# A change to a kernel

A Trainium2 kernel in raw Bass. Each change is traced through the code before it is run; then its result is given, and at the end why.

## The inputs

From the reference program:

~~~python
D_MODEL = 1024
BATCH = 1
SEQ = 256
DEPTH = 2
HEAD_DIM = 64
MIX_WIDTH = D_MODEL
DIFF_WIDTH = MIX_WIDTH // 2
DIFF_HEADS = DIFF_WIDTH // (2 * HEAD_DIM)
SWA_WIDTH = MIX_WIDTH - DIFF_WIDTH
SWA_Q_HEADS = SWA_WIDTH // HEAD_DIM
SWA_KV_HEADS = 2
SWA_GROUP = SWA_Q_HEADS // SWA_KV_HEADS
WINDOW = 128
BLOCK = 128
D_FF = ((8 * D_MODEL // 3 + 127) // 128) * 128
ROPE_THETA = 10000.0
ALPHA = (2.0 * DEPTH) ** 0.25
BETA = (8.0 * DEPTH) ** -0.25
LN_EPS = 1e-5
RMS_EPS = 1e-5
DQ = DIFF_HEADS * 2 * HEAD_DIM
DK = DIFF_HEADS * 2 * HEAD_DIM
DV = DIFF_HEADS * 2 * HEAD_DIM
SQ = SWA_Q_HEADS * HEAD_DIM
SK = SWA_KV_HEADS * HEAD_DIM
SV = SWA_KV_HEADS * HEAD_DIM
IN_COLS = DQ + DK + DV + SQ + SK + SV
CHUNK = 64
D_A = D_MODEL // 2
S5_H = 16
S5_G = D_A // S5_H
S5_P = 64
DT_MIN = 1e-3
DT_MAX = 1e-1
D_B = D_MODEL - D_A
POOL_WINDOWS = (2, 4, 8, 16)
POOL_GROUPS = len(POOL_WINDOWS)
POOL_C = D_B // POOL_GROUPS
SB_HEADS = 16
SB_HEAD_DIM = D_MODEL // SB_HEADS
TOP_K = 2
def setup_inputs(seed=0):
    out = dict(first_inputs(seed))
    for name, value in second_inputs(seed + 1).items():
        if name != "x":
            out[name + "_2"] = value
    return out
def setup_inputs(seed=0):
    import zlib
    import numpy as np
    out = dict(_drawn_inputs(seed))
    spreads = {}
    factors = {'swa_sink': 8.0,
     's5_lambda_re_2': 8.0,
     's5_b_im_2': 2.894,
     's5_c_re_2': 2.69,
     's5_c_im_2': 3.368,
     'ln_ffn_g_2': 3.963}
    for name, (base, spread) in spreads.items():
        noise = np.random.default_rng([zlib.crc32(name.encode()), seed]).standard_normal(out[name].shape)
        drawn = base * np.exp(spread * noise) if base else spread * noise
        out[name] = jnp.asarray(drawn.astype(out[name].dtype))
    for name, factor in factors.items():
        out[name] = (out[name] * factor).astype(out[name].dtype)
    return out
~~~

## The kernel

This version passes the check below. Parts that the changes do not touch are left out, as marked.

~~~python
import math
from contextlib import ExitStack, contextmanager
import numpy as np
import concourse.bass as bass
from concourse import mybir
ALU = mybir.AluOpType
ACT = mybir.ActivationFunctionType
F32 = mybir.dt.float32
F32R = mybir.dt.float32r
I32 = mybir.dt.int32
AX_X = mybir.AxisListType.X
P = 128
T = 256
TT = T // P
D = 1024
KD = D // P
# ... lines 17 to 19 left out
FF_STEPS = D_FF // HALF
UNIT = 2048
RAW = 6
# ... lines 23 to 25 left out
HD = 64
# ... lines 27 to 35 left out
FF_PEELED = 3
FF_ROUNDS = (FF_STEPS - 2 - FF_PEELED) // 2
# ... lines 38 to 50 left out
STREAM_AT = 17536
# ... lines 52 to 58 left out
SLOTS = 64
# ... lines 60 to 74 left out
XT_LO_AT = STREAM_AT + 4 * (2 * RAW * UNIT + TT * D + KD * T)
HT_AT = XT_LO_AT + 4 * (KD * T + 2 * TT * HALF)
GATE_AT = XT_LO_AT + 4 * KD * T
X_AT = STREAM_AT + 4 * 2 * RAW * UNIT
C_FREQ, C_TIME, C_PAR, C_END = 0, 32, 96, 98
class Tally:
    def __init__(self, engine):
        self.engine, self.n, self.term = engine, {}, {}
    def __call__(self, sem, k=1):
        self.n[id(sem)] = self.n.get(id(sem), 0) + k
        return self.n[id(sem)] + self.term.get(id(sem), 0)
    def ahead(self, sem, k):
        return self.n.get(id(sem), 0) + k + self.term.get(id(sem), 0)
    @contextmanager
    def loop(self, rounds, per_round):
        start = {id(s): self.n.get(id(s), 0) for s, _ in per_round}
        before = dict(self.n)
        with self.engine.Fori(0, rounds) as i:
            self.term = {id(s): i * k for s, k in per_round}
            yield i
        for s, k in per_round:
            assert self.n.get(id(s), 0) - start[id(s)] == k, (s, k, self.n.get(id(s), 0) - start[id(s)])
            self.n[id(s)] = start[id(s)] + rounds * k
        for key, n in self.n.items():
            assert key in start or n == before.get(key), "a semaphore waited for, but not named"
        self.term = {}
def program(nc, a, out):
    with ExitStack() as ctx:
        def sb(name, shape, dt=F32):
            return ctx.enter_context(nc.sbuf_tensor(name, shape, dt))
        def bank(name):
            return ctx.enter_context(nc.psum_tensor(name, [P, 512], F32))
        def sem(name):
            return ctx.enter_context(nc.semaphore(name))
        extra = sb("extra", [P, 2 * UNIT])
        raw = [sb(f"raw{i}", [P, UNIT]) for i in range(RAW)]
        hi = [sb(f"w_hi{i}", [P, UNIT], F32R) for i in range(RAW)]
        x = sb("x_rows", [P, TT, D])
        xt_hi = sb("xt_hi", [P, KD, T], F32R)
        xt_lo = sb("xt_lo", [P, KD, T], F32R)
        gate_h = sb("gate_h", [P, 2, TT, HALF])
        gate_act, h = gate_h[:, 0], gate_h[:, 1]
        ht_hi = sb("ht_hi", [P, 2, T], F32R)
        ht_lo = sb("ht_lo", [P, 2, T], F32R)
        ln_gb = sb("ln_gb", [P, 2, D])
        ident_first = sb("ident", [P, P])
        stats = sb("stats", [P, TT, 2, 6])
        moments = sb("moments", [P, TT, 2])
        rstd = sb("rstd", [P, TT, 1])
        minus_half = sb("minus_half", [P, 4])
        cst = sb("cst", [P, C_END])
        masks = sb("masks", [P, 2 * TT * HD + TT * T])
        rope = masks[:, 0:2 * TT * HD].rearrange("p (a t d) -> p a t d", a=2, t=TT)
        swa_mask = masks[:, 2 * TT * HD:2 * TT * HD + TT * T].rearrange("p (t c) -> p t c", t=TT)
        causal = sb("causal", [P, P + 1])
        gates = sb("gates", [P, TT, N_EXPERTS])
        small = sb("small", [P, 320])
        params = sb("params", [P, 1064])
        pool_w = sb("pool_w", [P, 4, P])
        rw_hi = sb("rw_hi", [P, KD, N_EXPERTS], F32R)
        rw_lo = sb("rw_lo", [P, KD, N_EXPERTS], F32R)
        before = sb("before", [P, N_EXPERTS, N_EXPERTS])
        half_pi = sb("half_pi", [P, 1])
        position = sb("position", [P, TT], I32)
        work = nc.alloc_sbuf_tensor_at("work", [P, 14336], F32, offset=WORK_AT)
        slot_mem = nc.alloc_sbuf_tensor_at("slot_mem", [P, 13600], F32R, offset=WORK_AT)
        lo = [nc.alloc_sbuf_tensor_at(f"w_lo{i}", [P, UNIT], F32R, offset=STREAM_AT + 4 * UNIT * i) for i in range(RAW)]
        late = [nc.alloc_sbuf_tensor_at(f"late{i}", [P, UNIT], F32, offset=STREAM_AT + 4 * UNIT * (RAW + i))
                for i in range(RAW)]
        pooled_t = nc.alloc_sbuf_tensor_at("pooled_t", [P, 4, T], F32, offset=XT_LO_AT)
        pool_rows = nc.alloc_sbuf_tensor_at("pool_rows", [P, TT, 512], F32, offset=HT_AT)
        x_low = nc.alloc_sbuf_tensor_at("x_low", [P, TT, D], F32R, offset=X_AT)
        ye_mem = nc.alloc_sbuf_tensor_at("ye_mem", [P, 2048], F32R, offset=GATE_AT)
        overflow = sb("overflow", [P, 1], I32)
        late_far = sb("late_far", [P, P + 2], F32R)
        ident_r = nc.alloc_sbuf_tensor_at("ident_r", [P, P], F32R, offset=IDENT_AT)
        ident = ident_r[:, :].bitcast(F32)
        swa_far = nc.alloc_sbuf_tensor_at("swa_far", [P, TT, T], F32R, offset=MASKS_AT + 8 * TT * HD)
        causal_far = nc.alloc_sbuf_tensor_at("causal_far", [P, P + 2], F32R, offset=CAUSAL_AT)
        y_pair, h_pair = ([ctx.enter_context(nc.psum_tensor(name, [P, TT, 512], F32)) for name in names]
                          for names in (("y0", "y1"), ("hh",)))
# ... lines 156 to 163 stand in the diff
        unit_used = sem("unit_used")
        const_loaded = sem("const_loaded")
        const_made = sem("const_made")
        before_made = sem("before_made")
        ident_made = sem("ident_made")
        masks_ready = sem("masks_ready")
        gb_loaded = sem("gb_loaded")
        x_loaded = [sem(f"x_loaded{t}") for t in range(TT)]
# ... lines 172 to 177 stand in the diff
        ht_lo_ready = sem("ht_lo_ready")
        var_ready = sem("var_ready")
        rstd_ready = sem("rstd_ready")
        x_ready = sem("x_ready")
        x_turned = sem("x_turned")
        xt_hi_ready = sem("xt_hi_ready")
        xt_lo_ready = sem("xt_lo_ready")
        tile_taken = sem("tile_taken")
        dve_link = sem("dve_link")
# ... lines 187 to 202 left out
        pt_ready = sem("pt_ready")
# ... lines 204 to 273 left out
        ye_high = [sem(f"ye_high{l}") for l in range(DEPTH)]
        he_ready = [sem(f"he_ready{l}") for l in range(DEPTH)]
        he_turned = [sem(f"he_turned{l}") for l in range(DEPTH)]
        turned_ready = [sem(f"turned_ready{l}") for l in range(DEPTH)]
        down_done = [sem(f"down_done{l}") for l in range(DEPTH)]
        x_turned_again = [sem(f"x_turned_again{l}") for l in range(DEPTH)]
        xt_again = [sem(f"xt_again{l}") for l in range(DEPTH)]
        ye_ready = [sem(f"ye_ready{l}") for l in range(DEPTH)]
# ... lines 282 to 287 stand in the diff
            ring.append([])
            for r in range(MOE_RING):
                a0, a1 = ((q + 2 * (r // 2) + k) % RAW + RAW * (r % 2) for k in range(2))
                if (q + 2 * (r // 2)) % RAW == RAW - 1:
                    a0, a1 = ((RAW - 1, RAW), (2 * RAW - 1, 0))[r % 2]
                ring[l].append(nc.alloc_sbuf_tensor_at(f"wide{l}_{r}", [P, 2 * UNIT], F32, offset=STREAM_AT + 4 * UNIT * a0)
                               if a1 == a0 + 1 else (both[a0], both[a1]))
# ... lines 295 to 298 left out
        def halves(slot):
            return (slot[0][:, :], slot[1][:, :]) if isinstance(slot, tuple) else (slot[:, 0:UNIT], slot[:, UNIT:2 * UNIT])
# ... lines 301 to 303 left out
        def _(sp):
            def units(at):
                return a["units"][bass.ds(at, 1)].rearrange("o p c -> (o p) c")
            def load_split(q, row):
                sp.dma_start(raw[q % RAW][:, :], a["units"][row]).then_inc(unit_loaded[q % RAW], 32)
            for q in range(RAW):
# ... lines 310 to 312 left out
            def load_wide(l, k, parts=range(2)):
                b = moe_buffer(0, k)
                slot, row = wide[l][b], a["pairs"][l * PAIRS * EXPERT_UNITS + k]
                if isinstance(slot, tuple) or len(parts) == 1:
                    for part in parts:
                        sp.dma_start(halves(slot)[part], row[:, part * UNIT:(part + 1) * UNIT]).then_inc(moe_loaded[b], 16)
                else:
                    sp.dma_start(slot[:, :], row).then_inc(moe_loaded[b], 32)
            def load_experts(l):
                q = BEFORE_MOE[l]
                for part in range(2):
                    sp.wait_ge(unit_used, q - 5 + part)
                    for k in (2, 3):
                        load_wide(l, k, (part,))
                for k, free in ((4, q - 2), (5, q - 2), (6, q - 1), (7, q), (8, q)):
                    sp.wait_ge(unit_used, free)
# ... lines 329 to 332 left out
            def load_rounds(first, last):
                with sp.Fori(0, last - first) as i:
                    for s in range(RAW):
                        sp.wait_ge(unit_used, (i + first - 1) * RAW + s + 1)
                        sp.dma_start(raw[s][:, :], units((i + first) * RAW + s)).then_inc(unit_loaded[s], 32)
            rounds = BEFORE_MOE[0] // RAW
# ... lines 339 to 341 left out
            for q in range(rounds * RAW, BEFORE_MOE[0]):
# ... lines 343 to 345 left out
                sp.wait_ge(unit_used, q - RAW + 1)
                load_split(q, q)
            load_experts(0)
            for q in range(BEFORE_MOE[0], BEFORE_MOE[1]):
# ... lines 350 to 357 left out
                else:
                    sp.wait_ge(unit_used, q - RAW + 1)
# ... lines 360 to 387 left out
        wt2 = carve(work, 2048, 2, 2, 3 * P)
# ... lines 389 to 393 left out
        after = carve(work, 8192 + 8 * ROW, 2, ROW)
# ... lines 395 to 458 left out
        turned = carve(work, 6144, 4, 2 * SLOTS)
# ... lines 460 to 473 left out
        def _(pool):
# ... lines 475 to 478 left out
            def load(dst, src, to=const_loaded):
                pool.dma_start(dst, src, allow_slow_non_contiguous=True).then_inc(to, 16)
# ... lines 481 to 491 left out
            pool.wait_ge(unit_loaded[2], 32)
# ... lines 493 to 579 left out
        def _(pe):
            seen = Tally(pe)
            n = [0]
            def unit(k):
                s = n[0] % RAW
                n[0] += 1
                pe.wait_ge(lo_ready, seen(lo_ready))
                return [w[s][:, :].rearrange("p (k c) -> p k c", k=k) for w in (hi, lo)]
            def xt_part(k, t):
                return xt_hi[:, k, t * P:(t + 1) * P], xt_lo[:, k, t * P:(t + 1) * P]
            def four(dst, w, u, t, meanwhile=None, first=None, last=None, meanwhile_at=3):
                first, last = u == 0 if first is None else first, u == 1 if last is None else last
                for k in range(4):
                    if meanwhile is not None and k == meanwhile_at:
                        meanwhile()
                    mm = mm3(pe, dst, xt_part(4 * u + k, t), (w[0][:, k], w[1][:, k]), first and k == 0, last and k == 3)
# ... lines 596 to 601 left out
            def turn_x(t, ready=x_ready):
                if ready is None and t == 1:
                    pe.wait_ge(x_loaded[1], 16)
                for b in range(2):
                    if ready is not None:
                        pe.wait_ge(ready, seen(ready))
                    turn_block(t, b, b, x)
            def turn_pair(r, get):
# ... lines 610 to 616 left out
            def first_tile(banks, half=None, second=lambda: turn_x(1)):
                w = []
                for u in range(2):
                    w.append(unit(4))
                    pe.wait_ge(xt_lo_ready, seen(xt_lo_ready))
                    mm = four(banks[0][:, :], w[u], u, 0, second if u == 1 else None)
                if half is not None:
                    mm.then_inc(half, 1)
                for u in range(2):
                    pe.wait_ge(xt_lo_ready, seen(xt_lo_ready))
                    four(banks[1][:, :], w[u], u, 1).then_inc(unit_used, 1)
            def tile(banks, half=None, middle=None, between=None, late=None):
                for u in range(2):
                    if u == 1 and middle is not None:
                        middle()
                    w = unit(4)
                    for t in range(TT):
                        if u == 0 and t == 1 and between is not None:
                            between()
                        if u == 1 and t == 1 and late is not None:
                            late()
                        mm = four(banks[t][:, :], w, u, t)
# ... lines 639 to 644 stand in the diff
                    for k in range(KD):
                        mm = mm3(pe, banks[t][:, 0:256], xt_part(k, t), (w[0][:, k], w[1][:, k]), k == 0, k == KD - 1)
                mm.then_inc(unit_used, 1)
            def output(halves, cols):
                w = []
                def part(t, at):
                    h_, c = divmod(at, 2)
                    if t == 0:
                        w.append(unit(4))
                    mm = four(y_bank[t][cols[c]][:, :], w[at], halves[h_], t, first=h_ == 0, last=h_ == 1)
                    if t == 1:
                        mm.then_inc(unit_used, 1)
# ... lines 657 to 664 left out
            def turn_h(p=False, tiles=TT):
                if p:
                    pe.wait_ge(p_loaded, seen(p_loaded, 16))
                else:
                    pe.wait_ge(h_ready, seen(h_ready, tiles))
# ... lines 670 to 673 left out
                mm.then_inc(h_turned, 1)
            def turn_half(t, bank_):
                pe.wait_ge(h_ready, seen(h_ready))
                for k in range(2):
                    mm = pe.transpose(bank_[:, k * P:(k + 1) * P], h[:, t, k * P:(k + 1) * P], ident[:, :])
                mm.then_inc(h_turned, 1)
            def half_down(w, t, c, first, last):
                for k in range(2):
                    left = ht_hi[:, k, t * P:(t + 1) * P], ht_lo[:, k, t * P:(t + 1) * P]
# ... lines 683 to 685 left out
            def down(first, last):
                w = unit(2)
                pe.wait_ge(ht_lo_ready, seen(ht_lo_ready))
                for t in range(TT):
                    for c in range(2):
                        mm = half_down(w, t, c, first, last)
                        if t == 0 and last:
                            mm.then_inc(y_half, 1)
                mm.then_inc(unit_used, 1)
# ... lines 695 to 716 left out
                    for q in range(4):
                        mm = pe.transpose(turn_bank[1][:, q * P:(q + 1) * P],
                                          b_w[:, ri, q].rearrange("p k f -> p (k f)"), ident[:, :])
                    mm.then_inc(win_turned, 1)
            def gated(ready, beside=None):
                peeled = FF_PEELED if beside is None else FF_STEPS - 2
                def step(j):
                    if beside is not None:
# ... lines 725 to 730 stand in the diff
                    down(j == 1, False)
                    if beside is not None:
                        beside(j, 2)
                    turn_h()
                first_tile(h_bank, half=first_half, second=lambda: turn_x(1, ready=ready))
# ... lines 736 to 742 stand in the diff
                else:
                    beside(FF_STEPS - 1, 0)
                gate_up = []
                for u in range(2):
                    gate_up.append(unit(4))
                    mm = four(h_bank[0][:, :], gate_up[u], u, 0)
                mm.then_inc(first_half, 1)
                before = unit(2)
                pe.wait_ge(ht_lo_ready, seen(ht_lo_ready))
# ... lines 752 to 755 left out
                final = unit(2)
                pe.wait_ge(ht_lo_ready, seen(ht_lo_ready))
                for c in range(2):
                    half_down(final, 0, c, False, True).then_inc(y_half, 1)
                for u in range(2):
                    four(h_bank[1][:, :], gate_up[u], u, 1).then_inc(unit_used, 1)
                half_down(before, 1, 1, False, False).then_inc(unit_used, 1)
                turn_half(1, h_bank[0])
                if beside is not None:
                    pe.wait_ge(win_copied, 8)
                turn_x(0)
                pe.wait_ge(ht_lo_ready, seen(ht_lo_ready))
                half_down(final, 1, 0, False, True).then_inc(y_half, 1)
                half_down(final, 1, 1, False, True).then_inc(unit_used, 1)
            def hybrid(l):
                def scores(i):
# ... lines 772 to 779 left out
                    for c in range(2):
                        rows = slice(HD * c, HD * c + HD)
                        mm = pe.matmul(score[t][:, c, 0:T], qt1[rows, i // 2, t * P:(t + 1) * P], kt1[rows, k_tile, :],
                                       start=True, stop=i < 8)
                    if i >= 8:
                        other = slice((1 - t) * P, (2 - t) * P)
# ... lines 786 to 789 left out
                def turn(i):
                    if i == 0:
                        pe.wait_ge(col_ready, seen.ahead(col_ready, 2))
# ... lines 793 to 802 left out
                def pv(i):
# ... lines 804 to 806 left out
                    if i < 8 or t == 0:
                        pe.wait_ge(pt_ready, seen(pt_ready))
# ... lines 809 to 812 left out
                    for c in range(1 if i < 8 else 2):
                        if i < 8:
                            cols = slice((i // 2) * P, (i // 2 + 1) * P)
                            dst = y_bank[t][0][:, cols]
                        else:
                            head = 2 * ((i - 8) // 2) + c
                            dst = y_bank[t][0][:, head * HD:(head + 1) * HD]
                            kv = head // (SWA_Q // 2)
                            cols = slice(512 + kv * HD, 512 + (kv + 1) * HD)
# ... lines 822 to 876 left out
            def stick_breaking():
# ... lines 878 to 896 left out
                def turn(p):
# ... lines 898 to 902 left out
                def pv(p):
                    if p == 0:
                        pe.wait_ge(tile_taken, seen(tile_taken, 2 * TT))
                    pe.wait_ge(pt_ready, seen(pt_ready))
# ... lines 907 to 944 left out
            def s5_and_pool():
                first_tile([y_bank[t][0] for t in range(TT)])
                w_u = [unit(4) for _ in range(2)]
                def features(m):
                    if m >= 2:
                        pe.wait_ge(u_ready, m - 1)
                    dst = y_bank[m % 2][1][:, (m // 2) * T:(m // 2 + 1) * T]
                    for u in range(2):
# ... lines 953 to 955 left out
                        if m == 3 and u == 0:
                            mm.then_inc(unit_used, 1)
# ... lines 958 to 970 left out
                def window_means():
                    pe.wait_ge(row_ready, seen(row_ready, TT))
                    pe.wait_ge(pool_loaded, 16 * 2)
                    for g in range(4):
# ... lines 975 to 978 left out
                        if g == 0:
                            mm.then_inc(unit_used, 1)
# ... lines 981 to 991 left out
                def outputs(c):
                    if c >= 2:
                        pe.wait_ge(y_read, c - 1)
                    dst = turn_bank[c % 2]
# ... lines 996 to 1040 left out
                pool_part(1, 0).then_inc(unit_used, 1)
                pool_part(1, 1).then_inc(unit_used, 2)
# ... lines 1043 to 1050 left out
                four(y_bank[1][0][:, :], w[0], 0, 1, first=False, last=True).then_inc(unit_used, 1)
                turn_x(0)
                four(y_bank[1][1][:, :], w[1], 0, 1, first=False, last=True).then_inc(unit_used, 1)
# ... lines 1054 to 1062 left out
            def before_experts(l):
# ... lines 1064 to 1084 left out
                for u in range(2):
                    four(y_bank[1][0][:, :], w[u], u, 1, meanwhile=turn_scores if u == 0 else None).then_inc(unit_used, 1)
# ... lines 1087 to 1089 left out
                mm.then_inc(unit_used, 1)
# ... lines 1091 to 1100 left out
                mm.then_inc(unit_used, 1)
# ... lines 1102 to 1107 left out
                pe.wait_ge(xe_ready[l], seen.ahead(xe_ready[l], 1))
# ... lines 1109 to 1128 left out
            def gathered_experts(l):
# ... lines 1130 to 1182 left out
                def pair(n_):
# ... lines 1184 to 1204 left out
                    if gathering:
                        pe.wait_ge(xe_ready[l], seen.ahead(xe_ready[l], 1))
# ... lines 1207 to 1271 left out
            for l in range(DEPTH):
                gated(None if l == 0 else x_ready)
                hybrid(l)
                gated(x_ready, beside=s5_weights if l == DEPTH - 1 else None)
# ... lines 1276 to 1282 left out
        def _(act):
# ... lines 1284 to 1289 left out
            def split(times=1):
                for _ in range(times):
                    r = n[0] % RAW
                    act.wait_ge(unit_loaded[r], seen(unit_loaded[r], 32))
                    act.activation(hi[r][:, :], raw[r][:, :], ACT.Copy).then_inc(hi_ready, 1)
# ... lines 1295 to 1297 left out
            def stage_done(units):
                seen(unit_used, base[0] + units - seen.n.get(id(unit_used), 0))
                base[0] += units
            def wait_units(k):
                act.wait_ge(unit_used, base[0] + k)
            def gated(aside=(), beside=None):
                def silu(t):
                    act.activation(gate_act[:, t], h_bank[t][:, 0:HALF], ACT.Silu).then_inc(gate_ready, 1)
                def silus():
                    act.wait_ge(first_half, seen(first_half))
                    silu(0)
                    act.wait_ge(unit_used, seen.ahead(unit_used, 2))
                    silu(1)
                def high_h():
# ... lines 1312 to 1326 stand in the diff
                split_to(3)
# ... lines 1328 to 1352 stand in the diff
                else:
                    beside(FF_STEPS - 1, 0)
                act.wait_ge(first_half, seen(first_half))
                silu(0)
                high_half(0, turn_bank[0])
                split_to(FF_UNITS + 2)
                wait_units(FF_UNITS - 2)
                silu(1)
# ... lines 1361 to 1366 stand in the diff
                act.activation(xt_hi[:, 4 * b:4 * b + 4, t * P:(t + 1) * P],
                               turn_bank[bank_][:, :].rearrange("p (k t) -> p k t", k=4), ACT.Copy)\
                    .then_inc(xt_hi_ready, 1)
            def high_xt(t):
                for b in range(2):
                    high_block(t, b, b)
            def turned_rows(dsts, scale=1.0):
                for r, dst in enumerate(dsts):
                    act.wait_ge(row_turned, seen(row_turned))
                    act.activation(dst, turn_bank[r % 2][:, :].rearrange("p (m t) -> p m t", m=2), ACT.Copy, scale=scale)\
# ... lines 1377 to 1389 left out
            def hybrid(l):
# ... lines 1391 to 1412 left out
                def copies(i):
                    act.wait_ge(prob_turned, 16 * l + i + 1)
                    n_ = T if i < 8 else 2 * T
                    act.activation(pt1[:, i % 2, 0:n_], turn_bank[i % 2][:, 0:n_], ACT.Copy).then_inc(pt_ready, 1)
# ... lines 1417 to 1433 left out
            def stick_breaking():
# ... lines 1435 to 1438 left out
                def sigmoids(p):
                    b = p % 2
                    act.wait_ge(scores_ready, seen(scores_ready))
                    if p >= 2:
                        act.wait_ge(w_ready, p - 1)
                    act.activation(left[:, b], score[0][:, :, 0:ROW], ACT.Sigmoid, scale=-SCALE).then_inc(left_ready, 1)
                    if p >= 2:
                        act.wait_ge(prob_turned, base + p - 1)
# ... lines 1447 to 1453 stand in the diff
                                   y_bank[b // 2][b % 2][:, :].rearrange("p (k t) -> p k t", k=2), ACT.Copy)\
                        .then_inc(xt_hi_ready, 1)
                for j in range(6):
                    split_to(2 * j + 4)
                    if 1 <= j <= 4:
                        dst = (qt2, kt2)[(j - 1) // 2]
                        k = 4 * ((j - 1) % 2)
                        turned_rows([dst[:, k + 2 * r:k + 2 * r + 2] for r in range(2)])
# ... lines 1462 to 1477 left out
            def s5_parameters():
                act.activation(rw_hi[:, :, :], router_w, ACT.Copy).then_inc(rw_hi_ready, 1)
# ... lines 1480 to 1491 left out
            def s5_outputs():
                act.wait_ge(zeros_made, 2)
                act.wait_ge(s5_loaded, 16 * 2)
                for g in range(2):
                    r = slice(P5 * g, P5 * g + P5)
                    for ri in range(2):
                        act.activation(c_w[r, 0, ri, :, H5 * g:H5 * g + H5], c_nat[r, ri], ACT.Copy,
# ... lines 1499 to 1515 left out
            def s5_and_pool():
# ... lines 1517 to 1519 left out
                for t in range(TT):
                    act.activation(ab_row[t], y_bank[t][0][:, :], ACT.Copy).then_inc(row_ready, 1)
                split_to(7)
                def features(m):
                    act.wait_ge(u_done, m + 1)
                    src = y_bank[m % 2][1][:, (m // 2) * T:(m // 2 + 1) * T].rearrange("p (n j) -> p j n", j=CHUNK)
                    act.activation(u_p[:, m], src, ACT.Copy).then_inc(u_copied, 1)
# ... lines 1527 to 1536 left out
                for b in range(2):
                    act.activation(pooled_t[:, 2 * b:2 * b + 2, :], y_bank[b][0][:, :].rearrange("p (g t) -> p g t", g=2),
                                   ACT.Copy).then_inc(pooled_ready, 1)
# ... lines 1540 to 1552 left out
                def high(c):
                    act.wait_ge(s5_dve, seen(s5_dve))
                    act.activation(xt_hi[:, c, :], y5[:, c], ACT.Copy).then_inc(xt_hi_ready, 1)
# ... lines 1556 to 1582 left out
            def before_experts(l):
# ... lines 1584 to 1588 left out
                act.activation(x_high[:, :, :], x[:, :, :], ACT.Copy).then_inc(x_high_ready, 1)
# ... lines 1590 to 1595 left out
                act.wait_ge(h_turned, seen(h_turned))
                act.activation(ht_hi[:, :, :].rearrange("p k t -> p (k t)"), turn_bank[0][:, :], ACT.Copy)\
                    .then_inc(ht_hi_ready, 1)
# ... lines 1599 to 1620 left out
            def gathered_experts(l):
                def pair(n_):
                    p, next_, gathering = n_ % 2, n_ < PAIRS - 1, n_ < GATHERING
                    act.wait_ge(gate_done[l], seen(gate_done[l]))
                    act.activation(silu, h_bank[0][:, :], ACT.Silu).then_inc(silu_ready[l], 1)
# ... lines 1626 to 1628 left out
                    act.activation(turned.rearrange("p k s -> p (k s)"), h_bank[0][:, :], ACT.Copy).then_inc(turned_ready[l], 1)
                    if gathering:
                        copy_xe(l, n_ // 2 + 1, 2 * p + 1, turn_bank[0])
                    for c, src in enumerate((h_bank[1], turn_bank[1])):
                        act.wait_ge(down_done[l], seen(down_done[l]))
                        act.activation(ye_hi[:, c, :], src[:, :], ACT.Copy).then_inc(ye_high[l], 1)
# ... lines 1635 to 1657 left out
            for l in range(DEPTH):
# ... lines 1659 to 1661 left out
                act.preload_act_table(ACT.Silu)
                if l < DEPTH - 1:
                    gated(aside=(s5_parameters,))
                else:
                    gated(aside=(lambda: None, s5_sines, s5_outputs), beside=s5_weights)
# ... lines 1667 to 1676 left out
        def _(dve):
# ... lines 1678 to 1683 left out
            def split(times=1):
                for _ in range(times):
                    r = n[0] % RAW
                    dve.wait_ge(hi_ready, seen(hi_ready))
                    dve.tensor_tensor(lo[r][:, :], raw[r][:, :], hi[r][:, :].bitcast(F32), ALU.subtract)\
                        .then_inc(lo_ready, 1)
# ... lines 1690 to 1692 left out
            def wait_units(k):
                dve.wait_ge(unit_used, base[0] + k)
            def low_h():
                dve.wait_ge(ht_hi_ready, seen(ht_hi_ready))
                dve.tensor_tensor(ht_lo[:, :, :].rearrange("p k t -> p (k t)"), turn_bank[0][:, :],
                                  ht_hi[:, :, :].bitcast(F32).rearrange("p k t -> p (k t)"), ALU.subtract)\
                    .then_inc(ht_lo_ready, 1)
            def low_half(t, bank_):
                dve.wait_ge(ht_hi_ready, seen(ht_hi_ready))
                at = (slice(None), slice(None), slice(t * P, (t + 1) * P))
                dve.tensor_tensor(ht_lo[at], bank_[:, 0:2 * P].rearrange("p (k c) -> p k c", k=2), ht_hi[at].bitcast(F32),
                                  ALU.subtract).then_inc(ht_lo_ready, 1)
            def gated(k, aside=(), looped=True):
# ... lines 1706 to 1717 stand in the diff
                split_to(3)
                product(1)
                split_to(4)
# ... lines 1721 to 1736 stand in the diff
                product(0)
                low_half(0, turn_bank[0])
                split_to(FF_UNITS + 2)
                norm_tile(0, k, 2 * ALPHA, 4 * LN_EPS, x_ready, [lambda: dve.wait_ge(y_half, seen(y_half))] * 2)
                product(1)
                low_half(1, h_bank[0])
                low_xt(0)
                norm_tile(1, k, 2 * ALPHA, 4 * LN_EPS, x_ready, [lambda: dve.wait_ge(y_half, seen(y_half)),
                                                                  lambda: wait_units(FF_UNITS)])
                base[0] += FF_UNITS
            def matrix_norm(k, units, cols=(0, 1)):
                norm_tile(0, k, ALPHA, LN_EPS, x_ready, [lambda: dve.wait_ge(y_half, seen(y_half))] * 2, cols)
                low_xt(0)
                norm_tile(1, k, ALPHA, LN_EPS, x_ready, [lambda: wait_units(units - 1), lambda: wait_units(units)], cols)
                base[0] += units
            def norm_tile(t, k, coef, eps, done, waits, cols=(0, 1)):
                for n_, c in enumerate(cols):
                    waits[n_]()
                    v = x[:, t, c * 512:(c + 1) * 512]
                    dve.scalar_tensor_tensor(out=v, in0=v, scalar=coef, in1=y_bank[t][c][:, :],
                                             op0=ALU.mult, op1=ALU.add).then_inc(dve_link, 1)
# ... lines 1758 to 1761 left out
                dve.tensor_scalar(moments[:, t, 1:2], moments[:, t, 1:2], eps, None, ALU.add).then_inc(var_ready, 1)
                dve.wait_ge(var_ready, seen(var_ready))
                dve.wait_ge(gb_loaded, 32 * (k + 1))
                link(dve.scalar_tensor_tensor(out=x[:, t, :], in0=x[:, t, :], scalar=moments[:, t, 0:1],
                                              in1=ln_gb[:, 0, :], op0=ALU.subtract, op1=ALU.mult))
                dve.wait_ge(rstd_ready, seen(rstd_ready))
                for c in range(2):
                    v = x[:, t, c * 512:(c + 1) * 512]
                    dve.scalar_tensor_tensor(out=v, in0=v, scalar=rstd[:, t, 0:1], in1=ln_gb[:, 1, c * 512:(c + 1) * 512],
                                             op0=ALU.mult, op1=ALU.add).then_inc(done, 1)
            def low_block(t, b, bank_):
                dve.wait_ge(xt_hi_ready, seen(xt_hi_ready))
                at = (slice(None), slice(4 * b, 4 * b + 4), slice(t * P, (t + 1) * P))
                dve.tensor_tensor(xt_lo[at], turn_bank[bank_][:, :].rearrange("p (k t) -> p k t", k=4),
                                  xt_hi[at].bitcast(F32), ALU.subtract).then_inc(xt_lo_ready, 1)
# ... lines 1777 to 1779 left out
            def reduce_angle(dst, src, whole):
                link(dve.tensor_scalar(whole, src, 1.0 / TWO_PI, ROUND, ALU.mult, ALU.add))
                link(dve.tensor_scalar(whole, whole, ROUND, None, ALU.subtract))
                for part, first in ((TP_HI, src), (TP_MID, dst), (TP_LO, dst)):
                    link(dve.scalar_tensor_tensor(out=dst, in0=whole, scalar=-part, in1=first, op0=ALU.mult, op1=ALU.add))
                return dve.tensor_scalar(dst, dst, PI_IN, -PI_IN, ALU.min, ALU.max)
            def make_lambda():
# ... lines 1787 to 1791 left out
                dve.tensor_reduce(lam_e, prod, AX_X, ALU.add).then_inc(lam_sums, 1)
# ... lines 1793 to 1834 left out
            def hybrid(l):
# ... lines 1836 to 1868 left out
                def combine(i):
# ... lines 1870 to 1876 left out
                    dve.scalar_tensor_tensor(out=p1[:, b], in0=e1[:, b, 1], scalar=ratio[:, b], in1=e1[:, b, 0],
                                             op0=ALU.mult, op1=ALU.add).then_inc(prob_ready, 1)
# ... lines 1879 to 1887 left out
                def sum_squares(t):
                    dve.wait_ge(mix_squared, TT * l + t + 1)
                    dve.tensor_reduce(ssq[:, t], heads(rot[:, t]), AX_X, ALU.add).then_inc(squares, 1)
# ... lines 1891 to 1923 left out
                dve.tensor_tensor(sink_e, neg_swa, rows, ALU.add).then_inc(sink_ready, 1)
# ... lines 1925 to 1940 left out
            def stick_breaking():
# ... lines 1942 to 1954 left out
                def low_bank(b):
                    dve.wait_ge(xt_hi_ready, seen(xt_hi_ready))
                    dve.tensor_tensor(xt_lo[:, 2 * b:2 * b + 2, :],
                                      y_bank[b // 2][b % 2][:, :].rearrange("p (k t) -> p k t", k=2),
                                      xt_hi[:, 2 * b:2 * b + 2, :].bitcast(F32), ALU.subtract).then_inc(xt_lo_ready, 1)
# ... lines 1960 to 2004 left out
            def s5_powers():
                def product(dst, left, right, op, n_):
                    dve.tensor_tensor(pow_tmp[:, 0, 0:n_], left[0], left[1], ALU.mult).then_inc(dve_link, 1)
                    dve.tensor_tensor(pow_tmp[:, 1, 0:n_], right[0], right[1], ALU.mult).then_inc(dve_link, 1)
                    dve.wait_ge(dve_link, seen(dve_link, 2))
                    link(dve.tensor_tensor(dst, pow_tmp[:, 0, 0:n_], pow_tmp[:, 1, 0:n_], op))
# ... lines 2011 to 2023 left out
            def s5_angles():
# ... lines 2025 to 2028 left out
                dve.tensor_tensor(trig[:, 0], trig[:, 0], trig[:, 1], ALU.subtract).then_inc(turns_ready, 1)
            def out_weights(k):
# ... lines 2031 to 2038 left out
                for g in range(2):
                    r, cols = slice(P5 * g, P5 * g + P5), slice(H5 * g, H5 * g + H5)
                    dve.tensor_tensor(c_w[r, k, 0, :, cols], c_tmp[r, 0, 0], c_tmp[r, 1, 1], ALU.subtract).then_inc(dve_link, 1)
# ... lines 2042 to 2049 left out
            def in_weights(c):
# ... lines 2051 to 2059 left out
                for g in range(2):
                    r, cols = slice(P5 * g, P5 * g + P5), slice(H5 * g, H5 * g + H5)
                    dve.tensor_tensor(b_w[r, 0, :, :, cols], b_tmp[r, 0], b_tmp[r, 1], ALU.subtract).then_inc(dve_link, 1)
# ... lines 2063 to 2072 left out
            def s5_and_pool():
# ... lines 2074 to 2086 left out
                def gelu(c, part):
                    if part == 0:
                        dve.wait_ge(y_part, c + 1)
                        dve.scalar_tensor_tensor(out=y5[:, c], in0=u_p[:, c].rearrange("p j n -> p (j n)"),
                                                 scalar=d_skip[:, c:c + 1], in1=turn_bank[c % 2][:, 0:T],
                                                 op0=ALU.mult, op1=ALU.add).then_inc(y_read, 1)
                    elif part == 1:
                        dve.wait_ge(s5_act, seen(s5_act))
                        dve.scalar_tensor_tensor(out=g1[c % 2], in0=g1[c % 2], scalar=1.0 / 0.044715, in1=y5[:, c],
                                                 op0=ALU.add, op1=ALU.mult).then_inc(s5_dve, 1)
# ... lines 2097 to 2103 left out
                def scan(c, between=((), (), (), ())):
# ... lines 2105 to 2118 left out
                    dve.tensor_tensor(m5[:, 0, 0], m5[:, 0, 0], m5[:, 1, 1], ALU.add).then_inc(dve_link, 1)
                    dve.tensor_tensor(m5[:, 0, 1], m5[:, 0, 1], m5[:, 1, 0], ALU.subtract).then_inc(dve_link, 1)
# ... lines 2121 to 2133 left out
                    dve.tensor_tensor(s[:, 0], m5[:, 0, 0], m5[:, 1, 1], ALU.subtract).then_inc(dve_link, 1)
                    dve.tensor_tensor(s[:, 1], m5[:, 0, 1], m5[:, 1, 0], ALU.add).then_inc(st_ready, 1)
# ... lines 2136 to 2168 left out
            def before_experts(l):
# ... lines 2170 to 2178 left out
                dve.tensor_tensor(r_sel, turned_s, bias, ALU.add).then_inc(dve_link, 1)
# ... lines 2180 to 2218 left out
                dve.tensor_scalar(slot_of, h_bank[0][:, 0:TT * N_EXPERTS].rearrange("p (t e) -> p t e", t=TT), ELSEWHERE,
                                  None, ALU.add).then_inc(dve_link, 1)
# ... lines 2221 to 2225 left out
                dve.tensor_tensor(x_low[:, :, :], x[:, :, :], x_high.bitcast(F32), ALU.subtract).then_inc(x_low_ready, 1)
# ... lines 2227 to 2250 left out
            def add_half(t, c):
                v = x[:, t, c * 512:(c + 1) * 512]
                dve.tensor_tensor(v, v, y_bank[t][c][:, :], ALU.add).then_inc(dve_link, 1)
# ... lines 2254 to 2256 left out
            def variance(t):
                dve.wait_ge(dve_link, seen(dve_link, 0))
                link(dve.bn_aggr(moments[:, t, :], stats[:, t].rearrange("p c s -> p (c s)")))
                dve.tensor_scalar(moments[:, t, 1:2], moments[:, t, 1:2], LN_EPS, None, ALU.add).then_inc(var_ready, 1)
                dve.wait_ge(var_ready, seen(var_ready))
            def apply_norm(t, done):
# ... lines 2263 to 2265 left out
                for c in range(2):
                    v = x[:, t, c * 512:(c + 1) * 512]
                    dve.scalar_tensor_tensor(out=v, in0=v, scalar=rstd[:, t, 0:1], in1=ln_gb[:, 1, c * 512:(c + 1) * 512],
                                             op0=ALU.mult, op1=ALU.add).then_inc(done, 1)
# ... lines 2270 to 2273 left out
            def mix_parts(l):
                for t in range(TT):
                    dve.scalar_tensor_tensor(out=x[:, t, :], in0=x_low[:, t, :].bitcast(F32), scalar=ALPHA, in1=ple_gate[:, t, :],
                                             op0=ALU.mult, op1=ALU.add).then_inc(x_rebuilt, 1)
                dve.wait_ge(x_rebuilt, TT * (l + 1))
                for t in range(TT):
                    dve.scalar_tensor_tensor(out=x[:, t, :], in0=x_high[:, t, :].bitcast(F32), scalar=ALPHA, in1=x[:, t, :],
                                             op0=ALU.mult, op1=ALU.add).then_inc(x_mixed, 1)
            def mix_input():
                for t in range(TT):
                    dve.scalar_tensor_tensor(out=x[:, t, :], in0=x[:, t, :], scalar=ALPHA, in1=ple_gate[:, t, :],
                                             op0=ALU.mult, op1=ALU.add).then_inc(x_mixed, 1)
# ... lines 2286 to 2299 left out
            def gathered_experts(l):
                def pair(n_):
# ... lines 2302 to 2307 left out
                    dve.tensor_reduce(gate_of[:, p], turn_bank[1][:, 0:T], AX_X, ALU.add).then_inc(spread_ready[l], 1)
# ... lines 2309 to 2491 left out
~~~

## The check

Each version is built for the chip and then run in the instruction-level simulator with its race detector on. The run must end, and the outputs must be finite and agree with the reference within bounds. A version can fail by a data race, a semaphore race, a deadlock, NaN or inf, wrong values, a read of memory that it has not written, or a refusal by the build. The simulator fills memory that was never written with NaN and refuses most reads of bytes that still belong to an earlier tile.

## Change 1, to the kernel above

~~~diff
--- before.py
+++ after.py
@@ -156,8 +156,8 @@
         y_bank = [[y_pair[c][:, t, :] for c in range(2)] for t in range(TT)]
         h_bank = [h_pair[0][:, t, :] for t in range(TT)]
         score = [h_pair[0], y_pair[1]]
-        turn_pair = ctx.enter_context(nc.psum_tensor("turn", [P, TT, 512], F32))
-        turn_bank = [turn_pair[:, t, :] for t in range(TT)]
+        turn_both = ctx.enter_context(nc.psum_tensor("turn", [P, TT, 512], F32))
+        turn_bank = [turn_both[:, t, :] for t in range(TT)]
         unit_loaded = [sem(f"unit_loaded{i}") for i in range(RAW)]
         hi_ready = sem("hi_ready")
         lo_ready = sem("lo_ready")
@@ -172,6 +172,8 @@
         first_half = sem("first_half")
         y_half = sem("y_half")
         gate_ready = sem("gate_ready")
+        gate_summed = sem("gate_summed")
+        lows_copied = sem("lows_copied")
         h_ready = sem("h_ready")
         h_turned = sem("h_turned")
         ht_hi_ready = sem("ht_hi_ready")
@@ -282,6 +284,7 @@
         block = ctx.enter_context(nc.Block())
         both = raw + late
         spare = nc.alloc_sbuf_tensor_at("spare", [P, 2 * UNIT], F32, offset=SPARE_AT)
+        xt_both = nc.alloc_sbuf_tensor_at("xt_both", [P, 2, KD, T], F32R, offset=STREAM_AT + 4 * (2 * RAW * UNIT + TT * D))
         xt_wide = nc.alloc_sbuf_tensor_at("xt_wide", [P, 2 * UNIT], F32, offset=STREAM_AT + 4 * (2 * RAW * UNIT + TT * D))
         ring = []
         for l, q in enumerate(BEFORE_MOE):
@@ -639,6 +642,19 @@
                         if t == 0 and u == 1 and half is not None:
                             mm.then_inc(half, 1)
                     mm.then_inc(unit_used, 1)
+            def turned_tile(up_free):
+                for u in range(2):
+                    w = unit(4)
+                    for b, dst in enumerate(h_bank + turn_bank):
+                        if u == 0 and b == 2 and up_free:
+                            pe.wait_ge(ht_lo_ready, seen.ahead(ht_lo_ready, 1))
+                        for k in range(4):
+                            cols = slice(b * P, (b + 1) * P)
+                            pe.matmul(dst.rearrange("p (v t) -> p v t", v=2), w[0][:, k, cols], xt_both[:, :, 4 * u + k, :],
+                                      start=u == 0 and k == 0, stop=False)
+                            mm = pe.matmul(dst[:, 0:T], w[1][:, k, cols], xt_hi[:, 4 * u + k, :], start=False,
+                                           stop=u == 1 and k == 3)
+                    mm.then_inc(unit_used, 1)
             def narrow_tile(banks):
                 w = unit(KD)
                 for t in range(TT):
@@ -725,6 +741,11 @@
                         beside(j, 0)
                     if j == 1:
                         pe.wait_ge(h_ready, seen(h_ready))
+                    if j > 1 and beside is None:
+                        turned_tile(j == 2)
+                        down(False, False)
+                        pe.wait_ge(h_ready, seen(h_ready))
+                        return
                     tile(h_bank, half=first_half, between=(lambda: turn_h(tiles=1)) if j == 1 else None)
                     if beside is not None:
                         beside(j, 1)
@@ -736,7 +757,7 @@
                 for j in range(1, peeled + 1):
                     step(j)
                 if beside is None:
-                    with seen.loop(FF_ROUNDS, [(lo_ready, 6), (h_ready, 2 * TT), (ht_lo_ready, 2)]):
+                    with seen.loop(FF_ROUNDS, [(lo_ready, 6), (h_ready, 2), (ht_lo_ready, 2)]):
                         step(FF_PEELED + 1)
                         step(FF_PEELED + 2)
                     n[0] += 6 * (FF_ROUNDS - 1)
@@ -1312,15 +1333,25 @@
                     act.wait_ge(h_turned, seen(h_turned))
                     act.activation(ht_hi[:, :, :].rearrange("p k t -> p (k t)"), turn_bank[0][:, :], ACT.Copy)\
                         .then_inc(ht_hi_ready, 1)
+                def both_silus():
+                    act.wait_ge(unit_used, seen.ahead(unit_used, 2))
+                    act.activation(gate_act[:, :, :], h_pair[0][:, :, T:2 * T], ACT.Copy).then_inc(lows_copied, 1)
+                    act.activation(h[:, :, :], turn_both[:, :, T:2 * T], ACT.Copy).then_inc(lows_copied, 1)
+                    act.wait_ge(gate_summed, seen(gate_summed))
+                    act.activation(gate_act[:, :, :], gate_act[:, :, :], ACT.Silu).then_inc(gate_ready, 1)
+                def high_turned():
+                    act.wait_ge(h_ready, seen(h_ready))
+                    act.wait_ge(unit_used, seen.ahead(unit_used, 3))
+                    act.activation(ht_hi[:, :, :], h[:, :, :], ACT.Copy).then_inc(ht_hi_ready, 1)
                 def high_half(t, bank_):
                     act.wait_ge(h_turned, seen(h_turned))
                     act.activation(ht_hi[:, :, t * P:(t + 1) * P], bank_[:, 0:2 * P].rearrange("p (k c) -> p k c", k=2),
                                    ACT.Copy).then_inc(ht_hi_ready, 1)
                 def step():
                     split()
-                    silus()
+                    both_silus()
                     split()
-                    high_h()
+                    high_turned()
                     split()
                     seen(unit_used, 3)
                 high_xt(1)
@@ -1328,25 +1359,29 @@
                 silus()
                 split_to(4)
                 high_h()
+                seen(h_ready, 2 * TT)
                 seen(unit_used, 2)
                 for j in range(1, (FF_PEELED if beside is None else FF_STEPS - 2) + 1):
                     ahead = peeled_splits(j)
+                    turned = j > 1 and beside is None
                     split_to(ahead[0])
                     if beside is not None:
                         beside(j, 0)
-                    silus()
+                    (both_silus if turned else silus)()
                     if beside is not None:
                         beside(j, 1)
                     split_to(ahead[1])
                     if beside is not None:
                         beside(j, 2)
-                    high_h()
+                    (high_turned if turned else high_h)()
+                    if j > 1 and not turned:
+                        seen(h_ready, TT)
                     split_to(ahead[2])
                     seen(unit_used, 3)
                     if j <= len(aside):
                         aside[j - 1]()
                 if beside is None:
-                    with seen.loop(FF_ROUNDS, [(s, 32) for s in unit_loaded] + [(unit_used, 6), (first_half, 2), (h_turned, 2)]):
+                    with seen.loop(FF_ROUNDS, [(s, 32) for s in unit_loaded] + [(unit_used, 6), (gate_summed, 2), (h_ready, 2)]):
                         step()
                         step()
                     n[0] += 6 * (FF_ROUNDS - 1)
@@ -1361,6 +1396,7 @@
                 high_half(1, h_bank[0])
                 high_xt(0)
                 split_to(FF_UNITS + 3)
+                seen(h_ready, TT)
                 stage_done(FF_UNITS)
             def high_block(t, b, bank_):
                 act.wait_ge(x_turned, seen(x_turned))
@@ -1447,7 +1483,7 @@
                     act.activation(taken[:, b], score[0][:, :, 0:ROW], ACT.Sigmoid, scale=SCALE).then_inc(taken_ready, 1)
                 def copies(p):
                     act.wait_ge(prob_turned, seen(prob_turned))
-                    act.activation(wt2[:, p % 2], turn_pair[:, :, 0:3 * P], ACT.Copy).then_inc(pt_ready, 1)
+                    act.activation(wt2[:, p % 2], turn_both[:, :, 0:3 * P], ACT.Copy).then_inc(pt_ready, 1)
                 def high_bank(b):
                     act.wait_ge(pv_done, base + 2 * b + 2)
                     act.activation(xt_hi[:, 2 * b:2 * b + 2, :],
@@ -1706,12 +1742,22 @@
                 def product(t):
                     dve.wait_ge(gate_ready, seen(gate_ready))
                     dve.tensor_tensor(h[:, t], h_bank[t][:, HALF:2 * HALF], gate_act[:, t], ALU.mult).then_inc(h_ready, 1)
+                def both_products():
+                    dve.wait_ge(lows_copied, seen(lows_copied))
+                    dve.tensor_tensor(gate_act[:, :, :], h_pair[0][:, :, 0:T], gate_act[:, :, :], ALU.add).then_inc(gate_summed, 1)
+                    dve.wait_ge(lows_copied, seen(lows_copied))
+                    dve.tensor_tensor(h[:, :, :], turn_both[:, :, 0:T], h[:, :, :], ALU.add).then_inc(dve_link, 1)
+                    dve.wait_ge(dve_link, seen(dve_link))
+                    dve.wait_ge(gate_ready, seen(gate_ready))
+                    dve.tensor_tensor(h[:, :, :], h[:, :, :], gate_act[:, :, :], ALU.mult).then_inc(h_ready, 1)
+                def low_turned():
+                    dve.wait_ge(ht_hi_ready, seen(ht_hi_ready))
+                    dve.tensor_tensor(ht_lo[:, :, :], h[:, :, :], ht_hi[:, :, :].bitcast(F32), ALU.subtract).then_inc(ht_lo_ready, 1)
                 def step():
                     split()
-                    for t in range(TT):
-                        product(t)
+                    both_products()
                     split()
-                    low_h()
+                    low_turned()
                     split()
                 low_xt(1)
                 product(0)
@@ -1721,16 +1767,20 @@
                 low_h()
                 for j in range(1, (FF_PEELED if looped else FF_STEPS - 2) + 1):
                     ahead = peeled_splits(j)
+                    turned = j > 1 and looped
                     split_to(ahead[0])
-                    for t in range(TT):
-                        product(t)
+                    if turned:
+                        both_products()
+                    else:
+                        for t in range(TT):
+                            product(t)
                     split_to(ahead[1])
-                    low_h()
+                    (low_turned if turned else low_h)()
                     split_to(ahead[2])
                     if j <= len(aside):
                         aside[j - 1]()
                 if looped:
-                    with seen.loop(FF_ROUNDS, [(hi_ready, 6), (gate_ready, 2 * TT), (ht_hi_ready, 2)]):
+                    with seen.loop(FF_ROUNDS, [(hi_ready, 6), (lows_copied, 4), (dve_link, 2), (gate_ready, 2), (ht_hi_ready, 2)]):
                         step()
                         step()
                     n[0] += 6 * (FF_ROUNDS - 1)
~~~

### Trace

1. The hunks in order.
 - `turn_pair` becomes `turn_both`, the same PSUM tensor.
 - New semaphores `gate_summed` and `lows_copied`.
 - `xt_both`, [P, 2, KD, T] F32R, is an alias at the address of `xt_wide`.
 - PE gets `turned_tile(up_free)`, which writes `h_bank` and `turn_bank`.
 - PE `step(j)` for j > 1 without `beside` becomes turned tile, `down`, one `h_ready` wait. The loop count for `h_ready` becomes 2.
 - ACT gets `both_silus` and `high_turned`, which touch `gate_act`, `h` and `ht_hi`, plus new peeled, loop and tail counts.
 - DVE gets `both_products` and `low_turned`, plus loop counts.

2. Addresses and rename. `xt_both` starts at STREAM_AT + 4*(2*RAW*UNIT + TT*D). XT_LO_AT is that plus 4*KD*T, so index 0 is `xt_hi` and index 1 is `xt_lo`, both written before `first_tile` ends its `xt_lo_ready` waits. The printed later use, `wt2` copies, is renamed too. This closes.

3. Shapes and arithmetic. D_FF = 2816, HALF = 256, FF_STEPS = 11, FF_ROUNDS = 3. For b = 0..3 the stationary columns are 128b..128b+127: b = 0, 1 are gate and land in `h_bank`, b = 2, 3 are up and land in `turn_bank`. The moving operand `xt_both[:, :, 4u+k, :]` has 2*256 = 512 columns, one full bank. Columns 0:256 collect hi*hi and then lo*hi; columns 256:512 collect hi*x_lo. The start flag occurs once per bank, at u = 0, k = 0, over the whole bank, so the later narrower matmul adds to written columns. The Trainium skill's PSUM page permits a synchronised read inside an accumulation group, so `stop=False` on the upper half does not change the data. The sum gives h as [feature, block, time], the layout of `ht_hi[:, k, t]`. Values close.

4. Operand legality. ACT and DVE read PSUM and write SBUF; each DVE add has only one PSUM input. Both are allowed by the PSUM page. This closes.

5. Are the PSUM banks free before `turned_tile` writes? At j = 2, `turn_bank[0]` was read by ACT and DVE for the h of step 1; the wait `seen.ahead(ht_lo_ready, 1)` stands before b = 2 at u = 0 and covers both. `h_bank` was read by the products of step 1, covered by the h_ready wait in `turn_h`. From j = 3 on, `pe.wait_ge(h_ready, seen(h_ready))` follows the final multiply of j-1, which itself follows `gate_ready`, `dve_link` and both `lows_copied`. All four banks are free.

6. Counts. PE: `h_ready` gets 2 at step 0, 2 at step 1, 1 for each turned step, 2 in a round of two steps. ACT: `seen(h_ready, 2 * TT)` covers steps 0 and 1, then one per turned step, `TT` at the tail. With `beside`, TT per step for j > 1. DVE per round: `lows_copied` 4, `dve_link` 2, `gate_ready` 2, `ht_hi_ready` 2. These agree with the bodies. ACT no longer consumes `first_half` or `h_turned` in turned steps, and PE no longer increments them there.

7. `ht_hi` overwrite. Step j starts with ACT's `unit_used` tally at 3j-1. `high_turned` waits for 3j+2, which includes `down` in step j, the last reader of the old `ht_hi` and `ht_lo`. DVE writes `ht_lo` after `ht_hi_ready`. This closes.

8. `gate_act` overwrite. ACT's low copy at step j follows its own `h_ready` wait of step j-1, so DVE's multiply has finished reading. This closes.

9. `h` overwrite. At step j ACT runs `act.activation(h[:, :, :], turn_both[:, :, T:2 * T], ACT.Copy)`. At step j-1 DVE runs `dve.tensor_tensor(ht_lo..., h[:, :, :], ht_hi..., ALU.subtract)`, a read of the same 2 KiB per partition. What orders that read before the write? ACT's waits before it are `h_ready` for j-1 (before the read), the split's `unit_loaded`, and `unit_used` up to 3j+1, the end of tile j. PE passes `ht_lo_ready` for j-1 only in `down` of step j, after tile j; `up_free` is true only at j = 2. The only possible link left is tile j's `lo_ready`, for units 3j-1 and 3j (from zero).

10. Where is unit 3j split? DVE's looped body is split, `both_products`, split, `low_turned`, split. If unit 3j were the third split of step j-1, DVE's FIFO order would cover the read. The tail settles the phase. After the loop DVE goes straight to `product(0)` and `low_half(0, turn_bank[0])`, with no split before them. PE signals `first_half`, then takes `before = unit(2)`, unit 31, and only after that can it run the half transpose that `low_half` awaits through ACT. So unit 31 must be split by the end of step 9: at least 32 splits, hence at least 14 at the end of step 3, as each loop step adds three.

11. Run the loop with 14. Step 4 on DVE: split unit 14, products, split unit 15, `low_turned`, split unit 16. Tile 5 uses units 14 and 15. Both are split before `low_turned` of step 4, so PE can finish tile 5 with that read pending. ACT at step 5 waits for `unit_used` 16, which tile 5 supplies, and writes `h`. More splits ahead only loosen this. Step 8 to 9: units 26 and 27 come before `low_turned(8)`, the same gap. Raw loads depend on older used units and add no edge to `low_turned`.

12. Could PE's `h_ready` wait close it? That increment is on the multiply, before `low_turned`. Could `ht_hi_ready`? It orders ACT before DVE, not the reverse. The gap stays: in real time a full tile usually hides it, but no semaphore orders the pair.

13. Remaining places. The DVE add into h and the multiply are separated by `dve_link`. The tail's `product(0)` writes h after `ht_hi_ready` of step 9, so ACT's read is over. `silu(0)` in the tail writes only `gate_act`. At step 2 the `up_free` wait protects the `turn_bank` readers. These close.

14. Weighing. Data layout, banks and tallies hold. One unordered pair remains: DVE's read of `h` in `low_turned(j-1)` against ACT's write of `h` in `both_silus` at step j, shown inside the loop by the split phase. Values would probably survive by timing, but a detector that follows semaphore order should report it. `peeled_splits` is left out, so whether step 3 already shows it is open. The forecast is a data race.

Verdict before the run: it fails with a data race (chance of passing: 13 in 100).

### Result

The version read memory that it had not written, or went out of bounds.

~~~text
RuntimeError: Attempt to read data for sbuf tensor xt_both_72 (id: 67) accessed memory that's potentially conflicting with
  - xt_hi (line 104, 
~~~

## Trying a fix

The message refuses a read through `xt_both` because the bytes conflict with `xt_hi`. The suffix 72 and id 67 belong to `xt_both`; line 104 belongs to `xt_hi`, and counts to the return inside `sb`. The rest is cut. `high_block` writes through the tensor `xt_hi`, `low_block` through `xt_lo`, and `turned_tile` reads both through the separately placed `xt_both`. The address arithmetic of step 2 is right, but ownership differs; the added allocation set this off. One tensor must own both halves, with `xt_hi` and `xt_lo` as views, as `gate_h` already does; this keeps the 512-column moving operand. `turn_both` needs no such cure. Steps 9 to 11 also hold: `low_turned` must be ordered before the next copy into `h`, which the wait under `up_free` can supply at every turned step.

~~~diff
--- before.py
+++ after.py
@@ -111,6 +111,6 @@
         hi = [sb(f"w_hi{i}", [P, UNIT], F32R) for i in range(RAW)]
         x = sb("x_rows", [P, TT, D])
-        xt_hi = sb("xt_hi", [P, KD, T], F32R)
-        xt_lo = sb("xt_lo", [P, KD, T], F32R)
+        xt_both = sb("xt_both", [P, 2, KD, T], F32R)
+        xt_hi, xt_lo = xt_both[:, 0], xt_both[:, 1]
         gate_h = sb("gate_h", [P, 2, TT, HALF])
         gate_act, h = gate_h[:, 0], gate_h[:, 1]
@@ -285,5 +285,4 @@
         both = raw + late
         spare = nc.alloc_sbuf_tensor_at("spare", [P, 2 * UNIT], F32, offset=SPARE_AT)
-        xt_both = nc.alloc_sbuf_tensor_at("xt_both", [P, 2, KD, T], F32R, offset=STREAM_AT + 4 * (2 * RAW * UNIT + TT * D))
         xt_wide = nc.alloc_sbuf_tensor_at("xt_wide", [P, 2 * UNIT], F32, offset=STREAM_AT + 4 * (2 * RAW * UNIT + TT * D))
         ring = []
@@ -743,5 +742,5 @@
                         pe.wait_ge(h_ready, seen(h_ready))
                     if j > 1 and beside is None:
-                        turned_tile(j == 2)
+                        turned_tile(True)
                         down(False, False)
                         pe.wait_ge(h_ready, seen(h_ready))
~~~

Writes and reads of the turned x now share one owner, and the combined 16 KiB per partition keeps every address. Waiting for `ht_lo_ready` inside each turned tile puts `low_turned` before the tile's `unit_used`, hence before ACT's copy into `h`; `seen.ahead` leaves the tallies alone, and the awaited work needs only the previous step's `down`. The main risk is a left-out use that needs `xt_hi` or `xt_lo` to be a tensor instead of a view. A pass is more likely than not. Chance of passing: 77 in 100.

The patched version failed with a data race.

~~~text
RaceCondition: Single-core race (core 0)
WRITE(gate_h) without proper synchronization with prior op READ(gate_h) which is DVE instruction #104, but this WRITE is only synchronized with DVE instructions through #102.
Prior Instruction I-11739 : DVE TensorTensor wait:S[ht_hi_ready]>=R[DVE_tmp_11736] out=[dt.float32r@ht_lo_set:[[512, 128], [1, 512]]] in=[dt.float32@gate_h_set+512:[[1024, 128], [1, 512]], dt.float32@ht_hi_set:[[512, 128], [1, 512]]] op=AluOpType.subtract  update:S[ht_lo_ready]++1
Current Instruction I-11747 : DVE TensorTensor wait:S[gate_ready]>=13 out=[dt.float32@gate_h_set+512:[[1024, 128], [1, 256]]] in=[dt.float32@hh_set+256:[[1024, 128], [1, 256]], dt.float32@gate_h_set:[[1024, 128], [1, 256]]] op=AluOpType.mult  update:S[h_ready]++1
~~~

### A second try, on top of the first

The first fault is gone: the read through `xt_both` is accepted, and another fault that it hid now shows. The prior operation, I-11739, is DVE #104, the read of `h` in `low_turned` of step 9. The current one, I-11747, waits for `gate_ready` 13, that is 4 from steps 0 and 1, 8 from eight turned steps and 1 in the tail, so it is `product(0)`. DVE is known finished only through #102. The tail's gate comes from `silu(0)` after `first_half`, and PE signals that before it waits for `ht_lo_ready` at `before`. Step 13 of the trace looked only at ACT's read. The old `low_h` read PSUM; `low_turned` reads `h`, which set this off. PE must wait before the tail's first tile, so that `first_half` carries the order to ACT and DVE; only the turned route needs it.

~~~diff
--- before.py
+++ after.py
@@ -763,4 +763,6 @@
                 else:
                     beside(FF_STEPS - 1, 0)
+                if beside is None:
+                    pe.wait_ge(ht_lo_ready, seen.ahead(ht_lo_ready, 1))
                 gate_up = []
                 for u in range(2):
~~~

The chain becomes `low_turned` of step 9, PE's wait, `first_half`, `silu(0)`, `gate_ready`, `product(0)`. The awaited count is the one that `before` takes next, so `seen.ahead` shifts no tally. Nothing circular arises: ACT's `high_turned` needs only `down` in step 9, already issued. Steps inside the loop are ordered by the wait in `turned_tile`. A later stage may still reveal a fault, but the printed accesses to `h`, `gate_act` and `ht_hi` appear ordered. Chance of passing: 85 in 100.

The patched version passed the check.

The run confirms that the patched version passes the check; it was not run on a chip. The loop wait made by `turned_tile(True)` was never tested alone. The patch cures both faults but adds more order than needed: PE's up matmuls, and the tail's first tile, lose their overlap with `low_turned`. "PE must wait" in the second cause is too strong: a DVE wait for `ht_lo_ready` directly before `product(0)` would order the same pair.

## Why change 1 failed

The rule that decides the first fault comes from the check's text, "refuses most reads of bytes that still belong to an earlier tile". Before the change ACT and DVE wrote these bytes, and PE read them, under the names `xt_hi` and `xt_lo`; change 1 kept the writers' names and moved only PE's read in `turned_tile` to a second tensor.

By the code's layout, the second half of `xt_both` starts at `XT_LO_AT`, 4 * KD * T = 8192 bytes after the first. `first_tile` waited for the low parts. A chip would therefore read the intended bytes: this refusal is the checker's only, and for it the merge changes ownership, not data. No chip run shows this.

The second fault is a pair that no semaphore orders in the program; no run shows that a chip would get wrong values from it. The Trainium skill's VectorE page says that the drain between two DVE instructions is no data fence for a read after a write, and the detector asks for a semaphore on this write after a read too. Before the change `low_h` did not read `h`, so `product(0)` had no such reader to wait for.

The trace in hindsight. Step 2 went wrong. It found both halves "written before `first_tile` ends its `xt_lo_ready` waits" and closed. It asked whether bytes and order match, and assumed that a second tensor name over live tensors may be read.

Step 13 closed the tail too soon. It asked whether ACT's read of `h` in `high_turned` is over before `product(0)`, and left out DVE's own read in `low_turned`. Step 14 therefore counted one unordered pair where there were at least two.

Step 8 ends rightly, but its reason fails at step 2: ACT has no `h_ready` wait in step 1, only the tally `seen(h_ready, 2 * TT)`. There PE's `h_ready` wait in `turn_h`, ahead of the `unit_used` of step 2's tile, orders the products of step 1 before ACT's low copy.

The race of steps 9 to 12 is a separate fault that the printed code supports, but no run shows it: the patch of the first try already held its wait. Recounting units 14 and 15 for tile 5 and 26 and 27 for tile 9 agrees with the trace. Even so, step 14 ranked this race first, although the refused read is certain as soon as `turned_tile` runs. In the patched version the one wait in `turned_tile` covers it, and a second wait before the tail's tile covers the pair that step 13 passed over.

To carry over. When a change adds a fixed-address SBUF tensor over tensors still in use, check that the bytes it reads were written under that tensor or a view of it; matching addresses and semaphores do not satisfy this simulator's ownership rule. When a change moves a read to another buffer, find the next write of that buffer on every route, the loop's tail and the reader's own engine included.
